# A change to a kernel

A Trainium2 kernel in raw Bass for eight cores. Each change is traced through the code before it is run; then its result is given, and at the end why.

## The inputs

From the reference program:

~~~python
D_MODEL = 1024
BATCH = 8
SEQ = 2048
DEPTH = 1
DEC_BATCH = 128
DEC_SEQ = 8
PAST_LEN = 16384
PAGE_SIZE = 128
RET_HEADS = 4
RET_DK = D_MODEL // RET_HEADS
RET_DV = D_MODEL // RET_HEADS
RET_WIDTH = RET_HEADS * RET_DV
RET_CHUNK = 128
ROPE_BASE = 10000.0
CONV_DIM = D_MODEL
CONV_WIDTH = 3
MEM_LEN = 256
MEM_HEADS = 4
MEM_HEAD_DIM = D_MODEL // MEM_HEADS
MEM_WIDTH = MEM_HEADS * MEM_HEAD_DIM
N_BRANCH = 3
EPS = 1e-6
IN_SIZES = (RET_HEADS * RET_DK, RET_HEADS * RET_DK, RET_WIDTH, RET_WIDTH,
            CONV_DIM, CONV_DIM, CONV_DIM, CONV_DIM,
            MEM_WIDTH, MEM_WIDTH, N_BRANCH * D_MODEL)
IN_TOTAL = sum(IN_SIZES)
kernel_name = 'hybrid_retention_shortconv_memxattn_step'
def setup_inputs(seed: int = 0) -> dict:
    key = jax.random.key(seed)
    ks = jax.random.split(key, 24)
    f32 = jnp.float32
    nrm = lambda k, s, sc: jax.random.normal(k, s, f32) * sc
    return {
        'x_prompt': nrm(ks[0], (BATCH, SEQ, D_MODEL), 1.0),
        'x_sample': nrm(ks[1], (DEC_BATCH, DEC_SEQ, D_MODEL), 1.0),
        'state_ret': nrm(ks[2], (DEPTH, DEC_BATCH, RET_HEADS, RET_DK, RET_DV), 0.5),
        'state_conv': nrm(ks[3], (DEPTH, DEC_BATCH, CONV_WIDTH - 1, CONV_DIM), 1.0),
        'cache_mem_k': nrm(ks[4], (DEPTH, DEC_BATCH, MEM_LEN, MEM_HEADS, MEM_HEAD_DIM), 1.0),
        'cache_mem_v': nrm(ks[5], (DEPTH, DEC_BATCH, MEM_LEN, MEM_HEADS, MEM_HEAD_DIM), 1.0),
        'mem_prompt': nrm(ks[6], (BATCH, MEM_LEN, D_MODEL), 1.0),
        'norm_g': 1.0 + nrm(ks[7], (DEPTH, D_MODEL), 0.02),
        'w_in': nrm(ks[8], (DEPTH, D_MODEL, IN_TOTAL), D_MODEL ** -0.5),
        'b_gate': nrm(ks[9], (DEPTH, N_BRANCH * D_MODEL), 0.02),
        'ret_norm_g': 1.0 + nrm(ks[10], (DEPTH, RET_HEADS, RET_DV), 0.02),
        'conv_w': nrm(ks[11], (DEPTH, CONV_WIDTH, CONV_DIM), CONV_WIDTH ** -0.5),
        'conv_b': nrm(ks[12], (DEPTH, CONV_DIM), 0.02),
        'w_ret_o': nrm(ks[13], (DEPTH, RET_WIDTH, D_MODEL), RET_WIDTH ** -0.5),
        'w_conv_o': nrm(ks[14], (DEPTH, CONV_DIM, D_MODEL), CONV_DIM ** -0.5),
        'w_mem_o': nrm(ks[15], (DEPTH, MEM_WIDTH, D_MODEL), MEM_WIDTH ** -0.5),
        'w_out': nrm(ks[16], (DEPTH, D_MODEL, D_MODEL), D_MODEL ** -0.5),
        'mem_norm_g': 1.0 + nrm(ks[17], (DEPTH, D_MODEL), 0.02),
        'w_mem_kv': nrm(ks[18], (DEPTH, D_MODEL, 2 * MEM_WIDTH), D_MODEL ** -0.5),
        'final_norm_g': 1.0 + nrm(ks[19], (D_MODEL,), 0.02),
    }
~~~

## The kernel

This version passes the check below. Parts that the changes do not touch are left out, as marked.

~~~python
import contextlib
import numpy as np
import concourse.bass as bass
import concourse.mybir as mybir
from concourse.bass_utils import run_bass_kernel_spmd
F32 = mybir.dt.float32
BF16 = mybir.dt.bfloat16
AF = mybir.ActivationFunctionType
ALU = mybir.AluOpType
AX = mybir.AxisListType
NCORES = 8
D = 1024
# ... lines 13 to 16 left out
NT = LP + NS
# ... lines 18 to 21 left out
NSLOT = 4
# ... lines 23 to 35 left out
    def up(self, *key):
        return self._count(1, key)
    def dma(self, *key):
        return self._count(16, key)
    def at(self, *key):
        return self.sem, self.numbers[key] if self.final else self.numbers.get(key, 1)
# ... lines 42 to 75 left out
def _wblocks():
    blocks = []
    for c in range(8):
        blocks.append([("w_in", 4096 + q * 1024 + c * 128, 128, q * 128) for q in range(4)])
    for j in range(4):
        blocks.append([("w_conv_o", j * 256, 256, 0), ("w_in", 10240 + 1024 + j * 256, 256, 256)])
        blocks.append([("w_mem_kv", j * 512, 512, 0)])
    for h in range(4):
        blocks.append([("w_in", 8192 + h * 256, 256, 0), ("w_in", 9216 + h * 256, 256, 256)])
    for j in range(4):
        blocks.append([("w_mem_o", j * 256, 256, 0), ("w_in", 10240 + 2048 + j * 256, 256, 256)])
    for h in range(4):
        blocks.append([("w_in", h * 256, 256, 0), ("w_in", 1024 + h * 256, 256, 256)])
        blocks.append([("w_in", 2048 + h * 256, 256, 0), ("w_in", 3072 + h * 256, 256, 256)])
    for j in range(4):
        blocks.append([("w_ret_o", j * 256, 256, 0), ("w_in", 10240 + j * 256, 256, 256)])
# ... lines 92 to 94 left out
W_CONV, W_P1, W_KV, W_MEM, W_P2, W_RET, W_P0, W_OUT = 0, 8, 9, 16, 20, 24, 32, 36
# ... lines 96 to 103 left out
def sl(g):
    return slice(GROUPS[g][0], GROUPS[g][0] + GROUPS[g][1])
# ... lines 106 to 111 left out
def _program(numbers, final):
# ... lines 113 to 134 left out
    with contextlib.ExitStack() as es:
# ... lines 136 to 140 left out
        hT = sb("hT", [128, 8, NT], BF16)
        ob = sb("ob", [128, 8, NT], BF16)
        mgd = sb("mgd", [128, 8, NT], BF16)
        wsl = [sb("w%d" % i, [128, 8, 512], BF16) for i in range(NSLOT)]
        gaux = sb("gaux", [128, D])
        qdecS = sb("qdecS", [128, 4, 8])
        idf = sb("idf", [128, 128]); idb = sb("idb", [128, 128], BF16); ones = sb("ones", [128, 128], BF16)
        mhalf = sb("mhalf", [128, 8])
        epsb = sb("epsb", [128, 2])
        svec = sb("svec", [128, 64]); hbg = sb("hbg", [128, 24])
# ... lines 151 to 154 left out
        bank = [es.enter_context(nc.psum_tensor("bank%d" % i, [128, 512], F32)) for i in range(8)]
        bankh = [b[:].bitcast(BF16) for b in bank]
# ... lines 157 to 162 left out
        w_in = [tally("w_in%d" % i) for i in range(NSLOT)]
# ... lines 164 to 167 left out
        cv_mm = tally("cv_mm"); cu_out = tally("cu_out"); pre_out = tally("pre_out"); cv_out = tally("cv_out")
        halo = tally("halo"); tap1 = tally("tap1"); tap2 = tally("tap2", tap1); silu_out = tally("silu_out")
        cb_out = tally("cb_out"); ob_cv = tally("ob_cv"); tail_mm = tally("tail_mm"); tail_out = tally("tail_out")
# ... lines 171 to 175 left out
        y_mm = tally("y_mm"); gl_mm = tally("gl_mm"); gl_out = tally("gl_out"); y_out = tally("y_out"); merged = tally("merged")
        ring_in = [tally("ring_in%d" % i) for i in range(4)]
        mz = tally("mz")
        mq_mm = tally("mq_mm"); mq_out = tally("mq_out"); mg_mm = tally("mg_mm"); mg_th = tally("mg_th"); mg_out = tally("mg_out")
        sq_mm = tally("sq_mm"); sq_out = tally("sq_out"); sg_mm = tally("sg_mm"); sg_th = tally("sg_th")
        sc_sum = tally("sc_sum"); s_max = tally("s_max"); sgs_out = tally("sgs_out", s_max); s_exp = tally("s_exp"); s_rec = tally("s_rec", s_max); s_p = tally("s_p", s_max)
        sp_tr = tally("sp_tr"); sp_out = tally("sp_out", s_max); so_out = tally("so_out", s_max); sf_tr = tally("sf_tr"); sf_out = tally("sf_out")
# ... lines 183 to 229 left out
        qms = H(5120, 1024); pms = H(10752, 1024)
        kvf = [H(6144 + i * 1024, 2048) for i in range(4)]
        kvr = [v.rearrange("p (j c m) -> p j c m", j=4, c=2) for v in kvf]
        gs = [F(10240, 256), F(11296, 256)]; Ps = H(10496, 256); osb = H(10624, 256)
# ... lines 234 to 263 left out
        def diag(t, half):
            a = t[:, half * 512:(half + 1) * 512]
            return bass.AP(tensor=a.tensor, offset=a.offset, ap=[a.ap[0], [128, 4], [40, 4], [1, 8]])
        def four(a):
            return a.rearrange("p (j r t) -> p j r t", j=4, r=4)
        def xtile_src(t):
            return xp[t * 128:(t + 1) * 128, :] if t < 16 else xs
        def W(i):
            return wsl[i % NSLOT]
        items = [(c, g) for g in range(5) for c in range(2)] + [(c, g) for c in range(2, 8) for g in range(5)]
        inum = {item: i for i, item in enumerate(items)}
        def wait_w(pe, i):
            pe.wait_ge(*w_in[i % NSLOT].at(i))
        def mm8(pe, out, lhs, rhs):
            for k in range(8):
                ins = pe.matmul(out, lhsT=lhs(k), rhs=rhs(k), start=k == 0, stop=k == 7)
            return ins
        def tensor(pe):
# ... lines 282 to 288 left out
            pe.wait_ge(*dve_const.at('idb'))
            for t in range(4):
                pe_xt(pe, t)
            evac = [cu_out, pre_out, cb_out, silu_out]
            for i, (c, g) in enumerate(items):
# ... lines 294 to 303 left out
                for x, off in enumerate((0, 256, 128, 384)):
# ... lines 305 to 307 left out
                    mm8(pe, bank[q % 6][:, 0:n], lambda k: w[:, k, off:off + 128], lambda k: hT[:, k, sl(g)]).then_inc(*cv_mm.up(i, x))
# ... lines 309 to 318 left out
                    if g == 3 and 3 <= c < 5 and x == 1:
# ... lines 320 to 325 left out
                        for k in range(8):
                            ins = pe.transpose(out=bankh[6 + t][:, k * 128:(k + 1) * 128], in_=memb[t][:, k * 128:(k + 1) * 128], identity=idb[:])
# ... lines 328 to 333 left out
        def pe_xt(pe, t):
            pe.wait_ge(*x_norm.at(t))
            if t >= 2:
                pe.wait_ge(*(x_hi if t % 2 else x_lo).at(t - 2))
            for k in range(8):
                ins = pe.transpose(out=bankh[6 + t % 2][:, k * 128:(k + 1) * 128], in_=hb[t % 4][:, k * 128:(k + 1) * 128], identity=idb[:])
            ins.then_inc(*x_tr.up(t))
        def pe_tails(pe):
            pe.wait_ge(*tail_in.at(7, 1))
            for x in range(2):
                pe.wait_ge(*m_out.at(x))
# ... lines 345 to 350 stand in the diff
                if b == 1 and q == 3:
                    pe_tails(pe)
                if b == 1 and q % 10 == 9:
                    pe_memkv(pe, q // 10)
        def pe_pgroup(pe, b, q):
            j, c, g = q // 10, q // 5 % 2, q % 5
            n = width(g)
            i = W_P1 + 2 * j if b == 1 else W_P2 + j
            w = W(i)
            if q % 10 == 0:
                wait_w(pe, i)
            if q < 5:
                if b == 1:
                    pe.wait_ge(*ob_cv.at(35 + g))
# ... lines 365 to 371 stand in the diff
                    pe.wait_ge(*mg_out.at(15, 1))
                elif q == 1:
                    pe.wait_ge(*at_exp.at(15, 3))
                else:
# ... lines 376 to 383 stand in the diff
            if j == 0:
                pe.wait_ge(*m_out.at(1))
                pe.wait_ge(*tail_out.at(1))
            for x in range(2):
                n = j * 2 + x
                if n >= 2:
                    pe.wait_ge(*kv_stg.at(n - 2))
                o = bank[6 + x]
                if j < 2:
                    for c2 in range(2):
                        c = x * 2 + c2
                        ins = mm8(pe, o[:, c2 * 256:c2 * 256 + 256], lambda k: w[:, k, c * 128:(c + 1) * 128], lambda k: memT[:, k, :])
                else:
                    ins = mm8(pe, o[:], lambda k: memT[:, k, x * 128:(x + 1) * 128], lambda k: w[:, k, :])
                ins.then_inc(*kv_mm.up(n))
        def pe_mproj(pe, n):
            if n == 0:
                pe.wait_ge(*y_out.at(1, 39))
            elif n == 1:
# ... lines 403 to 413 left out
        def pe_mq(pe, i):
# ... lines 415 to 417 left out
            for d in range(2):
                o = pe_mproj(pe, mnum['q', (i, d)])
                mm8(pe, o[:], lambda k: w[:, k, d * 128:(d + 1) * 128], lambda k: hT[:, k, sl(g)]).then_inc(*mq_mm.up(i, d))
        def pe_mg(pe, i, e):
# ... lines 422 to 424 left out
            mm8(pe, o[:], lambda k: w[:, k, 256 + e * 128:256 + (e + 1) * 128], lambda k: hT[:, k, sl(g)]).then_inc(*mg_mm.up(i, e))
        def pe_quad(pe, h, L):
            s = L % 4
            G = h * 8 + L
            pe.wait_ge(*ring_in[G % 4].at(G))
            src = qms if L < 4 else pms
            if L == 0:
                pe.wait_ge(*sq_out.at(h))
                if h > 0:
                    pe.wait_ge(*so_out.at(h - 1))
                else:
                    pe.wait_ge(*kv_stg.at(7))
            if L == 4:
                pe.wait_ge(*sp_out.at(h))
                pe.wait_ge(*s_exp.at(h))
            for ch in range(2):
                for j in range(4):
                    ins = pe.matmul(bank[7][32 * j:32 * j + 32, 0:256], lhsT=src[:, ch * 512 + (4 * j + s) * 32:ch * 512 + (4 * j + s) * 32 + 32],
                                    rhs=kvr[G % 4][:, j, ch, :], start=s == 0 and ch == 0, stop=s == 3 and ch == 1)
            ins.then_inc(*sc_sum.up(h, L))
        def pe_msq(pe, h):
            w = W(W_MEM + h)
            o = pe_mproj(pe, mnum['sq', (h,)])
            for d in range(2):
                ins = mm8(pe, o[:, d * 128:d * 128 + 128], lambda k: w[:, k, d * 128:(d + 1) * 128], lambda k: hT[:, k, LP:NT])
            ins.then_inc(*sq_mm.up(h))
            o = pe_mproj(pe, mnum['sg', (h,)])
            mm8(pe, o[:, 0:256], lambda k: hT[:, k, LP:NT], lambda k: w[:, k, 256:512]).then_inc(*sg_mm.up(h))
        def pe_mem(pe):
# ... lines 454 to 457 left out
            for i in range(16):
# ... lines 459 to 461 left out
                pe.wait_ge(*mq_out.at(i, 1))
                if i == 0:
                    pe.wait_ge(*y_out.at(1, 39))
                    pe.wait_ge(*kv_sb.at(7))
                for x in range(2):
                    if i > 0:
                        pe.wait_ge(*at_exp.at(i - 1, 2 * x + 1))
                    for c in (2 * x, 2 * x + 1):
                        for d in range(2):
                            ins = pe.matmul(bank[2 + x][:, (c % 2) * 256:(c % 2) * 256 + 256], lhsT=mq[i % 2][:, d * 512 + c * 128:d * 512 + c * 128 + 128],
# ... lines 472 to 477 stand in the diff
                if last:
                    pe_pgroup(pe, 2, 0)
                    pe_pgroup(pe, 2, 1)
                    pe_quad(pe, h, 6)
                pe.wait_ge(*at_p.at(i, 3))
                if g == 0 and h > 0:
                    pe.wait_ge(*sf_out.at(h - 1))
                if i > 0:
                    pe.wait_ge(*pt_out.at(i - 1))
                else:
                    pe.wait_ge(*kv_stg.at(6))
                for m in range(2):
                    for c in range(4):
                        ins = pe.transpose(out=bankh[6][:, m * 512 + c * 128:m * 512 + (c + 1) * 128],
                                           in_=mp[i % 2][:, c * 256 + m * 128:c * 256 + (m + 1) * 128], identity=idb[:])
                ins.then_inc(*pt_tr.up(i))
                if not last:
# ... lines 495 to 506 stand in the diff
                    pe_quad(pe, h, 7)
                pe.wait_ge(*pt_out.at(i))
                for e in range(2):
                    if i > 0:
                        pe.wait_ge(*av_out.at(i - 1, e))
                    for m in range(2):
                        ins = pe.matmul(bank[4 + e][:], lhsT=Vp[:, m, h * 256 + e * 128:h * 256 + (e + 1) * 128], rhs=mpt[i % 2][:, m * 512:m * 512 + 512],
# ... lines 514 to 521 stand in the diff
            pe.wait_ge(*pt_out.at(4 * h + 3))
            for e in range(2):
                ins = pe.transpose(out=bankh[6][:, e * 128:(e + 1) * 128], in_=osb[:, e * 128:(e + 1) * 128], identity=idb[:])
            ins.then_inc(*sf_tr.up(h))
        def pe_qk(pe, s, x, d):
            h, g = s // 4, s % 4
            w = W(W_RET + 2 * h)
            if x == 0 and d == 0:
                if g == 0:
                    wait_w(pe, W_RET + 2 * h)
                if s == 0:
# ... lines 533 to 537 left out
            ins = mm8(pe, bank[2 * x + d][:], lambda k: w[:, k, x * 256 + d * 128:x * 256 + (d + 1) * 128], lambda k: hT[:, k, sl(g)])
            if d == 1:
                ins.then_inc(*r_mm.up(s, x))
        def pe_vg(pe, s, c):
            h, g = s // 4, s % 4
            w = W(W_RET + 2 * h + 1)
            if g == 0 and c == 0:
                wait_w(pe, W_RET + 2 * h + 1)
            if c % 2 == 0:
                pe.wait_ge(*r_prod.at(s, c // 2, 3))
            mm8(pe, bank[c][:], lambda k: hT[:, k, g * 512 + c * 128:g * 512 + (c + 1) * 128], lambda k: w[:, k, :]).then_inc(*vg_mm.up(s, c))
        def pe_kt(pe, s):
# ... lines 550 to 552 left out
            for c in range(4):
                for d in range(2):
                    ins = pe.transpose(out=bankh[4][:, c * 256 + d * 128:c * 256 + (d + 1) * 128], in_=rk[:, d * 512 + c * 128:d * 512 + (c + 1) * 128], identity=idb[:])
# ... lines 556 to 562 left out
        def pe_st(pe, s, c):
            if c == 0:
                pe.wait_ge(*v_out.at(s, 3))
                pe.wait_ge(*kt_out.at(s, 3))
            elif c == 1:
                pe.wait_ge(*rs_out.at(s))
            else:
                pe.wait_ge(*st_out.at(s, c - 2))
            for d in range(2):
                ins = pe.matmul(bank[4 + c % 2][:, d * 256:(d + 1) * 256], lhsT=kdt[:, c, d * 128:(d + 1) * 128], rhs=vtm[:, c, :], start=True, stop=True)
            ins.then_inc(*st_mm.up(s, c))
# ... lines 574 to 589 left out
        def pe_ot(pe, s):
            pe.wait_ge(*o_norm.at(s))
            pe.wait_ge(*ss_new.at(4 * s + 3))
            for e in range(2):
                for c in range(4):
                    ins = pe.transpose(out=bankh[7][:, e * 512 + c * 128:e * 512 + (c + 1) * 128], in_=onb[:, c, e * 128:(e + 1) * 128], identity=idb[:])
            ins.then_inc(*ot_tr.up(s))
        def pe_sample(pe, n):
# ... lines 598 to 613 left out
            elif b == 0:
# ... lines 615 to 620 left out
        def pe_sqk(pe, h):
            w = W(W_RET + 2 * h)
            pe.wait_ge(*rg_silu.at(4 * h, 0))
            for x in range(2):
                for d in range(2):
                    ins = mm8(pe, bank[0][:, x * 256 + d * 128:x * 256 + (d + 1) * 128], lambda k: w[:, k, x * 256 + d * 128:x * 256 + (d + 1) * 128],
                              lambda k: hT[:, k, LP:NT])
            ins.then_inc(*sr_mm.up(h))
        def pe_svg(pe, h):
            w = W(W_RET + 2 * h + 1)
            pe.wait_ge(*rg_silu.at(4 * h, 1))
            mm8(pe, bank[1][:, 0:256], lambda k: hT[:, k, LP:NT], lambda k: w[:, k, 0:256])
            for e in range(2):
                ins = mm8(pe, bank[1][:, 256 + e * 128:256 + (e + 1) * 128], lambda k: w[:, k, 256 + e * 128:256 + (e + 1) * 128], lambda k: hT[:, k, LP:NT])
# ... lines 635 to 640 left out
        def pe_skt(pe, h):
            if h > 0:
                pe.wait_ge(*ot_out.at(4 * h - 1, 1))
            for d in range(2):
                ins = pe.transpose(out=bankh[7][:, d * 128:(d + 1) * 128], in_=rS[:, d, 1, :], identity=idb[:])
# ... lines 646 to 651 left out
        def pe_ret(pe):
            for s in range(16):
                h, g = s // 4, s % 4
                pe_qk(pe, s, 0, 0)
                if s > 0:
                    pe_st(pe, s - 1, 2)
# ... lines 658 to 660 left out
                if s > 0:
                    pe_st(pe, s - 1, 3)
# ... lines 663 to 675 left out
                    pe_sqk(pe, h)
                pe_vg(pe, s, 2)
                if s > 0:
                    pe_sample(pe, 4 * s - 2)
                pe_kt(pe, s)
                pe_vg(pe, s, 3)
                if s > 0:
                    pe_sample(pe, 4 * s - 1)
                if g == 0:
                    pe_svg(pe, h)
# ... lines 686 to 694 stand in the diff
                n = width(g)
                for c in range(8):
                    q = g * 8 + c
                    w = W(W_P0 + c // 2)
                    if g == 0 and c % 2 == 0:
                        wait_w(pe, W_P0 + c // 2)
                    if c == 0:
                        pe.wait_ge(*(ot_out.at(12 + g, 1) if g < 4 else sx_ob.at(3, 1)))
                    if q < 2:
                        pe.wait_ge(*rg_silu.at(15, 3))
# ... lines 705 to 707 left out
                    mm8(pe, bank[b][:, 0:n], lambda k: w[:, k, (c % 2) * 128:(c % 2) * 128 + 128], lambda k: ob[:, k, sl(g)]).then_inc(*y_mm.up(0, q))
                    mm8(pe, bank[b + 1][:, 0:n], lambda k: w[:, k, 256 + (c % 2) * 128:256 + (c % 2) * 128 + 128], lambda k: hT[:, k, sl(g)]).then_inc(*gl_mm.up(0, q))
                    if g == 0:
                        if c < 2:
                            pe_st(pe, 15, 2 + c)
# ... lines 713 to 720 left out
                    elif c % 2 and g < 4 and 4 * g + c // 2 >= 6:
# ... lines 722 to 724 left out
        def pe_final(pe, t):
# ... lines 726 to 732 left out
            for j in range(2):
                if t >= 2:
                    pe.wait_ge(*f_add.at(t - 2, j))
                mm8(pe, bank[4 + 2 * (t % 2) + j][:], lambda k: mgd[:, k, t * 128:(t + 1) * 128], lambda k: wo[j][:, k, :]).then_inc(*f_mm.up(t, j))
        def wait_wo(pe, j):
            pe.wait_ge(*wo_in.at(1))
        def scalar(act):
            act.wait_ge(*pool_const.at())
            for t in range(4):
                act_xsq(act, t)
            act_xlo(act, 0)
            act_xlo(act, 2)
            act.wait_ge(*dve_const.at('svec'))
            for i, (c, g) in enumerate(items):
                n = width(g)
                def v3(a):
# ... lines 749 to 756 stand in the diff
                    act.activation(out=memb[t], in_=memx[t], func=AF.Square, scale=1.0 / 32, accum_out=ssb[:, 16 + t:17 + t]).then_inc(*m_sq.up(t))
                act.wait_ge(*cv_mm.at(i, 0))
                if i >= 2:
                    act.wait_ge(*pre_out.at(i - 2))
                act.copy(out=t_cu[i % 2][:, 0:n], in_=bank[q % 6][:, 0:n]).then_inc(*cu_out.up(i))
                if i == 0:
                    act_xsq(act, 4)
                    act_xsq(act, 5)
                act.wait_ge(*pre_out.at(i))
                if i >= 3:
                    act.wait_ge(*ob_cv.at(i - 3))
# ... lines 768 to 773 stand in the diff
            act_mem(act)
            act_project(act, 2, 2)
            act_ret(act)
            act_last(act)
        def act_xsq(act, t):
            act.wait_ge(*x_in[t % 6].at(t))
            if t > 0:
                act.wait_ge(*x_sq.at(t - 1))
            if t >= 6:
                act.wait_ge(*x_var.at(t - 6))
            act.activation(out=xjunk, in_=xbuf[t % 6], func=AF.Square, scale=1.0 / 32, accum_out=ssb[:, t % 6:t % 6 + 1]).then_inc(*x_sq.up(t))
        def act_xstat(act, i):
            for t in (2 * i + 6, 2 * i + 7):
                if t < NTILE:
                    act_xsq(act, t)
        def act_xlo(act, t):
            act.wait_ge(*x_tr.at(t))
# ... lines 791 to 797 stand in the diff
                    for x in range(2):
                        n = q // 10 * 2 + x
                        act.wait_ge(*kv_sb.at(n))
                        if n >= 2:
                            act.wait_ge(*o_kv[x].at(n - 2))
                        act.copy(out=stg[x], in_=bank[6 + x][:]).then_inc(*kv_stg.up(n))
        def act_pgroup(act, b, q):
            n = width(q % 5)
            act.wait_ge(*gl_mm.at(b, q))
            if q >= 4:
# ... lines 808 to 814 stand in the diff
                if i >= 2:
                    act.wait_ge(*at_mm.at(i - 2, 1))
                act.activation(out=mq[i % 2][:, d * 512:d * 512 + 512], in_=bank[mnum['q', (i, d)] % 2][:], func=AF.Copy, scale=1.0 / 16).then_inc(*mq_out.up(i, d))
        def act_mg(act, i, e):
            act.wait_ge(*mg_mm.at(i, e))
            if i >= 2:
                act.wait_ge(*av_out.at(i - 2, e))
            elif i == 1:
                act.wait_ge(*o_kv[e].end())
            act.activation(out=mg[(i % 2) * 2 + e], in_=bank[mnum['g', (i, e)] % 2][:], func=AF.Tanh, scale=0.5).then_inc(*mg_th.up(i, e))
        def act_msq(act, h):
            act.wait_ge(*sq_mm.at(h))
            act.wait_ge(*mz.at())
            if h > 0:
                act.wait_ge(*sc_sum.at(h - 1, 3))
            for d in range(2):
                ins = act.activation(out=diag(qms, d), in_=four(bank[mnum['sq', (h,)] % 2][:, d * 128:d * 128 + 128]), func=AF.Copy, scale=1.0 / 16)
# ... lines 832 to 835 left out
            act.activation(out=gs[h % 2], in_=bank[mnum['sg', (h,)] % 2][:, 0:256], func=AF.Tanh, scale=0.5).then_inc(*sg_th.up(h))
        def act_mem(act):
# ... lines 838 to 842 left out
            for i in range(16):
# ... lines 844 to 846 left out
                for c in range(4):
# ... lines 848 to 851 left out
                    act.activation(out=mp[i % 2][:, c * 256:(c + 1) * 256], in_=bank[2 + c // 2][:, (c % 2) * 256:(c % 2) * 256 + 256], func=AF.Exp,
                                   bias=nmx[i % 2][:, c:c + 1], scale=1.0, accum_out=rdx[i % 2][:, c:c + 1]).then_inc(*at_exp.up(i, c))
                if i < 15:
                    act_mq(act, i + 1)
                    act_mg(act, i + 1, 0)
                    if g == 2:
                        act.wait_ge(*s_max.at(h))
                        act.activation(out=Ps, in_=bank[7][:, 0:256], func=AF.Exp, bias=nm_s, scale=1.0, accum_out=rd_s).then_inc(*s_exp.up(h))
# ... lines 860 to 869 left out
        def act_sfin(act, h):
            act.wait_ge(*sf_tr.at(h))
            act.copy(out=ob[:, h * 2:h * 2 + 2, LP:NT], in_=bankh[6][:, 0:256].rearrange("p (c t) -> p c t", c=2)).then_inc(*sf_out.up(h))
# ... lines 873 to 882 left out
        def act_squares(act, s):
            for c in range(4):
# ... lines 885 to 887 left out
                act.activation(out=scr[c % 2], in_=bank[4 + c // 2][:, (c % 2) * 256:(c % 2) * 256 + 256], func=AF.Square, scale=1.0 / 16,
# ... lines 889 to 897 left out
        def act_kt(act, s):
# ... lines 899 to 903 left out
            for c in range(4):
                act.activation(out=kdt[:, c, :], in_=bankh[4][:, c * 256:(c + 1) * 256], func=AF.Copy, scale=kdecC[:, s // 4:s // 4 + 1]).then_inc(*kt_out.up(s, c))
        def act_ot(act, s):
            h, g = s // 4, s % 4
            act.wait_ge(*ot_tr.at(s))
            for e in range(2):
                act.activation(out=ob[:, h * 2 + e, sl(g)], in_=bankh[7][:, e * 512:(e + 1) * 512], func=AF.Copy, scale=gretT[:, h * 2 + e:h * 2 + e + 1]).then_inc(*ot_out.up(s, e))
        def act_ssq(act, h):
# ... lines 912 to 916 left out
            for e in range(2):
                act.activation(out=sxq[:, e * 128:(e + 1) * 128], in_=bank[6][:, e * 128:(e + 1) * 128], func=AF.Square, scale=1.0 / 16).then_inc(*sx_sq.up(h, e))
        def act_sroot(act, h):
# ... lines 920 to 922 left out
            act.activation(out=srs, in_=bank[6][:, 256:384], func=AF.Sqrt, bias=epsb[:, 0:1], scale=1.0).then_inc(*sx_root.up(h))
# ... lines 924 to 932 left out
        def act_ret(act):
            for s in range(16):
# ... lines 935 to 943 left out
                if g == 1:
# ... lines 945 to 947 left out
                    act.copy(out=ktS, in_=bankh[7][:, 0:256]).then_inc(*kts_out.up(h))
# ... lines 949 to 964 left out
        def act_last(act):
# ... lines 966 to 968 left out
            for g in range(5):
                n = width(g)
                for c in range(8):
                    q = g * 8 + c
                    act.wait_ge(*gl_mm.at(0, q))
                    if q >= 4:
                        act.wait_ge(*y_out.at(0, q - 4))
                    elif q == 0:
                        act.wait_ge(*r_rot.at(15, 1, 1))
                    act.activation(out=u_gl[q % 4][:, 0:n], in_=bank[2 * (q % 2) + 1][:, 0:n], func=AF.Tanh, bias=hbg[:, c:c + 1], scale=0.5).then_inc(*gl_out.up(0, q))
# ... lines 979 to 990 left out
                    elif c % 2 and g < 4 and 4 * g + c // 2 >= 6:
# ... lines 992 to 994 left out
        def act_final(act, t):
# ... lines 996 to 998 left out
            elif t == 0:
# ... lines 1000 to 1002 left out
            act.activation(out=fsq[t % 2], in_=fx[t % 6], func=AF.Square, scale=1.0 / 32, accum_out=ssb[:, 24 + t % 6:25 + t % 6]).then_inc(*f_sq.up(t))
        def vector(dve):
            dve.wait_ge(*c_in.at('ident'))
            dve.tensor_copy(out=idb[:], in_=idf[:]).then_inc(*dve_const.up('idb'))
# ... lines 1007 to 1009 left out
            dve.tensor_scalar(out=hbg[:], in0=bg, scalar1=0.5, scalar2=None, op0=ALU.mult).then_inc(*dve_const.up('svec'))
# ... lines 1011 to 1021 left out
            for i, (c, g) in enumerate(items):
# ... lines 1023 to 1047 left out
                dve.tensor_tensor(out=cur, in0=v3(bank[(q + 1) % 6][:, 0:n]), in1=v3(t_cu[i % 2][:, 0:n]), op=ALU.mult).then_inc(*pre_out.up(i))
# ... lines 1049 to 1064 left out
                if g == 3 and 3 <= c < 5:
                    t = c - 3
                    dve.wait_ge(*m_tr.at(t))
                    dve.tensor_copy(out=memT[:, :, t * 128:(t + 1) * 128], in_=bankh[6 + t].rearrange("p (k t) -> p k t", k=8)).then_inc(*m_out.up(t))
# ... lines 1069 to 1072 left out
                dve.tensor_tensor(out=tc, in0=bank[(q + 2) % 6][:, 0:n], in1=tc, op=ALU.mult).then_inc(*cb_out.up(i))
# ... lines 1074 to 1083 left out
        def dve_xhi(dve, t):
            dve.wait_ge(*x_tr.at(t))
            dve.tensor_copy(out=hT[:, :, t * 128:(t + 1) * 128], in_=bankh[7].rearrange("p (k t) -> p k t", k=8)).then_inc(*x_hi.up(t))
# ... lines 1087 to 1092 left out
                if b == 1 and q % 10 == 9:
                    j = q // 10
                    for x in range(2):
                        n = j * 2 + x
                        dve.wait_ge(*kv_mm.at(n))
                        if j < 2:
                            ch = j * 4 + x * 2
                            dve.tensor_copy(out=KT[:, ch:ch + 2, :], in_=bank[6 + x][:].rearrange("p (c m) -> p c m", c=2)).then_inc(*kv_sb.up(n))
                        else:
                            dve.tensor_copy(out=Vp[:, x, (j - 2) * 512:(j - 1) * 512], in_=bank[6 + x][:]).then_inc(*kv_sb.up(n))
# ... lines 1103 to 1109 stand in the diff
                dve.scalar_tensor_tensor(out=mgd[:, c, sl(g)], in0=t_gl[q % 4][:, 0:n], scalar=1.0, in1=y, op0=ALU.add, op1=ALU.mult).then_inc(*y_out.up(b, q))
            else:
                if q >= 2:
                    dve.wait_ge(*merged.at(b, q - 2))
                dve.scalar_tensor_tensor(out=t_y2[q % 2][:, 0:n], in0=t_gl2[q % 4][:, 0:n], scalar=1.0, in1=y, op0=ALU.add, op1=ALU.mult).then_inc(*y_out.up(b, q))
        def dve_mg(dve, i, e):
            t = mg[(i % 2) * 2 + e]
            dve.wait_ge(*mg_th.at(i, e))
            dve.scalar_tensor_tensor(out=t, in0=t, scalar=1.0, in1=bank[mnum['g', (i, e)] % 2][:], op0=ALU.add, op1=ALU.mult).then_inc(*mg_out.up(i, e))
        def dve_msg(dve, h):
            dve.wait_ge(*sg_th.at(h))
            dve.scalar_tensor_tensor(out=gs[h % 2], in0=gs[h % 2], scalar=1.0, in1=bank[mnum['sg', (h,)] % 2][:, 0:256], op0=ALU.add, op1=ALU.mult).then_inc(*sgs_out.up(h))
        def dve_mem(dve):
# ... lines 1123 to 1125 left out
            for i in range(16):
# ... lines 1127 to 1145 left out
                dve.tensor_copy(out=mpt[i % 2], in_=bankh[6]).then_inc(*pt_out.up(i))
                if i < 15:
                    dve_mg(dve, i + 1, 1)
                    if g == 3:
                        dve_msg(dve, h + 1)
                if i == 15:
                    dve_pgroup(dve, 2, 0)
                    dve_pgroup(dve, 2, 1)
                if g == 2:
                    dve.wait_ge(*s_exp.at(h))
# ... lines 1156 to 1168 stand in the diff
                    if h > 0:
                        dve.wait_ge(*sf_tr.at(h - 1))
                    dve.tensor_tensor(out=osb, in0=bank[7][:, 0:256], in1=gs[h % 2], op=ALU.mult).then_inc(*so_out.up(h))
                for e in range(2):
                    dve.wait_ge(*av_mm.at(i, e))
                    dve.wait_ge(*mg_out.at(i, e))
# ... lines 1175 to 1180 stand in the diff
        def dve_state(dve, s, c):
            h, k = s // 4, (s % 4) * 4 + c
            dve.wait_ge(*st_mm.at(s, c))
            if k >= 2:
                dve.wait_ge(*(st_bf.at(s, c - 2) if c >= 2 else st_bf.at(s - 1, c + 2)))
            elif k == 0 and h > 0:
                dve.wait_ge(*st_bf.at(s - 1, 2))
            elif k == 1 and h > 0:
                dve.wait_ge(*o_nrp.at(h - 1))
            if k == 0:
# ... lines 1191 to 1277 left out
        def dve_last(dve):
            for g in range(5):
                n = width(g)
                for c in range(8):
                    q = g * 8 + c
                    dve.wait_ge(*gl_out.at(0, q))
# ... lines 1284 to 1296 left out
                    elif c % 2 and g < 4 and 4 * g + c // 2 >= 6:
# ... lines 1298 to 1315 left out
        def w_load(pool, i):
            if i >= NBLK:
                return
            if i >= NSLOT:
                pool.wait_ge(*w_last(i - NSLOT))
            pool.dma_start(out=wsl[i % NSLOT][:].rearrange("p k n -> p (k n)"), in_=wb[i]).then_inc(*w_in[i % NSLOT].dma(i))
        def w_last(i):
            if i < W_P1:
                return cv_mm.at(inum[i, 4], 3)
            if i < W_MEM:
                j = (i - W_P1) // 2
                return gl_mm.at(1, j * 10 + 9) if (i - W_P1) % 2 == 0 else kv_mm.at(j * 2 + 1)
# ... lines 1328 to 1330 left out
            if i < W_RET:
                return gl_mm.at(2, (i - W_P2) * 10 + 9)
            if i < W_P0:
                s = (i - W_RET) // 2 * 4 + 3
                return r_mm.at(s, 1) if (i - W_RET) % 2 == 0 else vg_mm.at(s, 3)
            assert False
        def ring_fill(pool, G):
            if G >= 32:
                return
            if G >= 4:
                pool.wait_ge(*sc_sum.at((G - 4) // 8, (G - 4) % 8))
            h, L = G // 8, G % 8
            pool.dma_start(out=kvf[G % 4], in_=(cmk if L < 4 else cmv)[h, L % 4]).then_inc(*ring_in[G % 4].dma(G))
        def gpsimd(pool):
# ... lines 1345 to 1349 left out
            w_load(pool, 0)
            for t in range(4):
                pool_xrstd(pool, t)
            w_load(pool, 1)
            for i, (c, g) in enumerate(items):
# ... lines 1355 to 1360 left out
                        if items[i - 4][1] == 3:
                            pool.wait_ge(*tail_in.at(items[i - 4][0], 0))
                    pool.memset(pre[i % 4][:, 0:2], 0.0).then_inc(*halo.up(i))
                elif g < 4:
                    p = inum[c, g - 1]
                    pool.wait_ge(*pre_out.at(p))
                    pool.tensor_copy(out=pre[i % 4][:, 0:2], in_=pre[p % 4][:, 512:514]).then_inc(*halo.up(i))
                else:
                    if c >= 2:
                        pool.wait_ge(*tap2.at(inum[c - 2, 4]))
# ... lines 1371 to 1377 stand in the diff
                    t = c - 2
                    s = ssb[:, 16 + t:17 + t]
                    pool.wait_ge(*m_sq.at(t))
                    pool.tensor_scalar(out=s, in0=s, scalar1=EPS, scalar2=None, op0=ALU.add).then_inc(*m_var.up(t))
                    pool.wait_ge(*m_var.at(t))
                    pool.tensor_tensor(out=s, in0=s, in1=mhalf[:, 0:1], op=ALU.pow).then_inc(*m_rstd.up(t))
                if i in (3, 5):
                    w_load(pool, (i + 1) // 2)
                if g == 3:
                    pool.wait_ge(*pre_out.at(i))
                    pool.tensor_copy(out=tl[:, c, 0:2], in_=pre[i % 4][:, 512:514]).then_inc(*tail_in.up(c, 0))
                elif g == 4:
                    pool.wait_ge(*pre_out.at(i))
                    pool.tensor_copy(out=tl[:, c, 2:34].rearrange("p (b r) -> p b r", r=2), in_=preS[c % 2][:, :, 8:10]).then_inc(*tail_in.up(c, 1))
                pool.wait_ge(*cb_out.at(i))
                pool.wait_ge(*silu_out.at(i))
                pool.tensor_tensor(out=ob[:, c, sl(g)], in0=t_cv[i % 3][:, 0:n], in1=t_th[i % 3][:, 0:n], op=ALU.mult).then_inc(*ob_cv.up(i))
                if g == 4:
                    w_load(pool, c + NSLOT)
            for j in range(4):
                w_load(pool, W_P1 + 2 * j + NSLOT)
                w_load(pool, W_KV + 2 * j + NSLOT)
                if j == 0:
# ... lines 1401 to 1403 left out
                    pool.memset(pms, 0.0).then_inc(*mz.up())
                ring_fill(pool, j)
            for i in range(16):
# ... lines 1407 to 1411 left out
                if g == 2:
                    w_load(pool, W_MEM + h + NSLOT)
# ... lines 1414 to 1424 left out
        def pool_project(pool, w0):
            b = 2
            for j in range(4):
                for c in range(2):
                    for g in range(5):
                        q = (j * 2 + c) * 5 + g
                        n = width(g)
                        m = mgd[:, j * 2 + c, sl(g)]
                        pool.wait_ge(*y_out.at(b, q))
                        pool.tensor_tensor(out=m, in0=t_y2[q % 2][:, 0:n], in1=m, op=ALU.add).then_inc(*merged.up(b, q))
                w_load(pool, w0 + j + NSLOT)
        def pool_rot(pool, s, x):
# ... lines 1437 to 1442 left out
            elif x == 0:
# ... lines 1444 to 1458 left out
        def pool_kdm(pool, m):
            h = m // 4
            if m % 4 == 0:
                pool.wait_ge(*kts_out.at(h))
                if h == 0:
                    pool.wait_ge(*hc_in.at())
            if m > 0:
                pool.wait_ge(*sk_mm.at(4 * m - 1))
            pool.tensor_tensor(out=kdmall, in0=ktS.unsqueeze(1).to_broadcast([128, 4, 256]),
                               in1=rmd[:, 4 * m:4 * m + 4].unsqueeze(2).to_broadcast([128, 4, 256]), op=ALU.mult).then_inc(*kd_out.up(m))
# ... lines 1469 to 1476 left out
        def pool_sob(pool, h):
            for e in range(2):
                pool.wait_ge(*sx_norm.at(h, e))
                pool.tensor_tensor(out=ob[:, h * 2 + e, LP:NT], in0=snorm[:, e * 128:(e + 1) * 128], in1=sgate[h % 2][:, e * 128:(e + 1) * 128],
                                   op=ALU.mult).then_inc(*sx_ob.up(h, e))
        def pool_ret(pool):
            for s in range(16):
                h, g = s // 4, s % 4
                if s > 0 and g != 1:
                    pool_kdm(pool, s - 1)
                pool_rot(pool, s, 0)
                if g == 1:
                    pool_kdm(pool, s - 1)
# ... lines 1490 to 1492 left out
                if g == 1 and h > 0:
                    pool_sob(pool, h - 1)
                pool.wait_ge(*r_rot.at(s, 0, 1))
                if g == 0:
                    pool.wait_ge(*qdec_in.at(h))
                if s > 0:
                    pool.wait_ge(*o_mm.at(s - 1, 1))
                pool.tensor_tensor(out=rqd.rearrange("p (x t) -> p x t", t=128), in0=rq.rearrange("p (x t) -> p x t", t=128),
                                   in1=qdecC[h % 2].unsqueeze(1).to_broadcast([128, 8, 128]), op=ALU.mult).then_inc(*qd_out.up(s))
                if g == 0:
# ... lines 1503 to 1513 stand in the diff
                    q = g * 8 + c
                    m = mgd[:, c, sl(g)]
                    pool.wait_ge(*y_out.at(0, q))
                    pool.tensor_tensor(out=m, in0=u_y[q % 4][:, 0:n], in1=m, op=ALU.add).then_inc(*merged.up(0, q))
                    if g == 0 and c == 4:
                        for j in range(2):
                            pool.wait_ge(*sx_mm.at(63))
                            if j == 0:
                                pool.wait_ge(*ss_new.at(63))
                                for i in range(6):
# ... lines 1524 to 1530 left out
                        pool_frstd(pool, 4 * g + c // 2 - 6)
            for t in range(10, NTILE):
                pool_frstd(pool, t)
        def sync(sp):
            sp.dma_start(out=qdecS[:].rearrange("p h i -> p (h i)"), in_=c_qdecS.rearrange("h i -> (h i)").partition_broadcast(128)).then_inc(*c_in.dma('qdecS'))
            sp.dma_start(out=svt[0:24, :], in_=b_gate.rearrange("(j p) -> j p", p=128)).then_inc(*c_in.dma('bg'))
            sp.dma_start(out=svt[24:32, :], in_=conv_b.rearrange("(c p) -> c p", p=128)).then_inc(*c_in.dma('cb'))
            sp.dma_start(out=svt[32:40, :], in_=ret_norm_g.rearrange("(c p) -> c p", p=128)).then_inc(*c_in.dma('rg'))
            sp.dma_start(out=svt[40:64, :], in_=conv_w.rearrange("t (c p) -> (t c) p", p=128)).then_inc(*c_in.dma('cw'))
            sp.dma_start(out=idf[:], in_=c_ident).then_inc(*c_in.dma('ident'))
            sp.dma_start(out=grow, in_=norm_g.rearrange("(o d) -> o d", o=1)).then_inc(*g_in.dma('x'))
# ... lines 1542 to 1547 stand in the diff
            sp.wait_ge(*x_norm.at(NTILE - 1))
            sp.dma_start(out=gaux[:], in_=mem_norm_g.partition_broadcast(128)).then_inc(*g_in.dma('mem'))
            for t in range(2):
                sp.dma_start(out=memx[t], in_=memp[t * 128:(t + 1) * 128, :]).then_inc(*m_in[t].dma(t))
            sp.wait_ge(*tail_out.at(0))
            sp.wait_ge(*tail_out.at(1))
            sp.dma_start(out=ncp, in_=tst[0:2, :]).then_inc(*o_nc.dma('p'))
            sp.dma_start(out=ncs, in_=tst[2:34, :]).then_inc(*o_nc.dma('s'))
            for n in range(8):
                j, x = n // 2, n % 2
                sp.wait_ge(*kv_stg.at(n))
# ... lines 1559 to 1566 left out
            sp.wait_ge(*sc_sum.at(3, 7))
# ... lines 1568 to 1619 left out
        def cos_sin(sp, s):
            if s >= 2:
                sp.wait_ge(*r_prod.at(s - 2, 1, 3))
            sp.dma_start(out=csb[s % 2][:, 0:512], in_=c_cos[:, sl(s % 4)]).then_inc(*cs_in[s % 2].dma(s, 'cos'))
            sp.dma_start(out=csb[s % 2][:, 512:1024], in_=c_sin[:, sl(s % 4)]).then_inc(*cs_in[s % 2].dma(s))
# ... lines 1625 to 1638 left out
def kernel(x_prompt, x_sample, state_ret, state_conv, cache_mem_k, cache_mem_v, mem_prompt,
           norm_g, w_in, b_gate, ret_norm_g, conv_w, conv_b, w_ret_o, w_conv_o, w_mem_o,
# ... lines 1641 to 1645 left out
    shared = {
# ... lines 1647 to 1649 left out
        "wb": _pack_weights({"w_in": f(w_in).reshape(D, 13312), "w_ret_o": f(w_ret_o).reshape(D, D),
# ... lines 1651 to 1682 left out
~~~

## The check

Each version is built for the chip and then run in the instruction-level simulator with its race detector on. The run must end, and the outputs must be finite and agree with the reference within bounds. A version can fail by a data race, a semaphore race, a deadlock, NaN or inf, wrong values, a read of memory that it has not written, or a refusal by the build. The simulator fills memory that was never written with NaN and refuses most reads of bytes that still belong to an earlier tile.

## Change 1, to the kernel above

~~~diff
--- before.py
+++ after.py
@@ -345,6 +345,8 @@
                 for c in range(4):
                     ins = pe.matmul(bank[6 + x][0:34, c * 128:(c + 1) * 128], lhsT=tl[:, 4 * x + c, :], rhs=idf[:, :], start=True, stop=True)
                 ins.then_inc(*tail_mm.up(x))
+        def pbank(b, q, x=0):
+            return bank[(2 * q + x + (4 if b == 1 else 0)) % 6]
         def pe_project(pe, b, q0=0):
             for q in range(q0, 40):
                 pe_pgroup(pe, b, q)
@@ -365,7 +367,9 @@
                 else:
                     pe.wait_ge(*(av_out.at(12 + g, 1) if g < 4 else sf_out.at(3)))
             if q < 3:
-                if b == 1:
+                if b == 1 and q < 2:
+                    pe.wait_ge(*(pre_out.at(39) if q else silu_out.at(38)))
+                elif b == 1:
                     pe.wait_ge(*silu_out.at(39))
                     pe.wait_ge(*cb_out.at(39))
                 elif q == 0:
@@ -376,8 +380,8 @@
                     pe.wait_ge(*av_out.at(15, 1))
             else:
                 pe.wait_ge(*y_out.at(b, q - 3))
-            mm8(pe, bank[(2 * q) % 6][:, 0:n], lambda k: w[:, k, c * 128:(c + 1) * 128], lambda k: ob[:, k, sl(g)]).then_inc(*y_mm.up(b, q))
-            mm8(pe, bank[(2 * q + 1) % 6][:, 0:n], lambda k: w[:, k, 256 + c * 128:256 + (c + 1) * 128], lambda k: hT[:, k, sl(g)]).then_inc(*gl_mm.up(b, q))
+            mm8(pe, pbank(b, q)[:, 0:n], lambda k: w[:, k, c * 128:(c + 1) * 128], lambda k: ob[:, k, sl(g)]).then_inc(*y_mm.up(b, q))
+            mm8(pe, pbank(b, q, 1)[:, 0:n], lambda k: w[:, k, 256 + c * 128:256 + (c + 1) * 128], lambda k: hT[:, k, sl(g)]).then_inc(*gl_mm.up(b, q))
         def pe_memkv(pe, j):
             wait_w(pe, W_KV + 2 * j)
             w = W(W_KV + 2 * j)
@@ -472,6 +476,9 @@
                                             rhs=KT[:, h * 2 + d, :], start=d == 0, stop=d == 1)
                     ins.then_inc(*at_mm.up(i, x))
                 last = i == 15
+                if g == 3:
+                    pe_quad(pe, h, 4)
+                    pe_quad(pe, h, 5)
                 if not last:
                     pe_mq(pe, i + 1)
                     pe_mg(pe, i + 1, 0)
@@ -495,12 +502,7 @@
                     pe_mg(pe, i + 1, 1)
                     if g == 3:
                         pe_msq(pe, h + 1)
-                    if g == 2:
-                        pe.wait_ge(*s_p.at(h))
-                        for m in range(2):
-                            ins = pe.transpose(out=bankh[7][:, 512 + m * 128:512 + (m + 1) * 128], in_=Ps[:, m * 128:(m + 1) * 128], identity=idb[:])
-                        ins.then_inc(*sp_tr.up(h))
-                    else:
+                    if g != 2:
                         pe_quad(pe, h, 2 * g)
                         pe_quad(pe, h, 2 * g + 1)
                 else:
@@ -514,8 +516,10 @@
                                         start=m == 0, stop=m == 1)
                     ins.then_inc(*av_mm.up(i, e))
                 if g == 2:
-                    pe_quad(pe, h, 4)
-                    pe_quad(pe, h, 5)
+                    pe.wait_ge(*s_p.at(h))
+                    for m in range(2):
+                        ins = pe.transpose(out=bankh[7][:, 512 + m * 128:512 + (m + 1) * 128], in_=Ps[:, m * 128:(m + 1) * 128], identity=idb[:])
+                    ins.then_inc(*sp_tr.up(h))
             pe_sfin(pe, 3)
         def pe_sfin(pe, h):
             pe.wait_ge(*so_out.at(h))
@@ -686,9 +690,9 @@
                 pe_sc(pe, s)
                 if g == 0:
                     pe_ssc(pe, h)
+                pe_st(pe, s, 0)
                 if s > 0:
                     pe_ot(pe, s - 1)
-                pe_st(pe, s, 0)
                 pe_st(pe, s, 1)
         def pe_last(pe):
             for g in range(5):
@@ -749,8 +753,6 @@
                     return a if g < 4 else a.rearrange("p (b t) -> p b t", t=8)
                 cur = pre[i % 4][:, 2:514] if g < 4 else preS[c % 2][:, :, 2:10]
                 q = 4 * i
-                if i > 0:
-                    act_xstat(act, i - 1)
                 if g == 1 and 2 <= c < 4:
                     t = c - 2
                     act.wait_ge(*m_in[t].at(t))
@@ -768,6 +770,7 @@
                 act.activation(out=v3(t_cv[i % 3][:, 0:n]), in_=cur, func=AF.Identity, bias=cbias[:, c:c + 1], scale=cw[:, 2, c:c + 1]).then_inc(*cv_out.up(i))
                 if i < 7:
                     act_xlo(act, 2 * i + 4)
+                act_xstat(act, i)
                 act.wait_ge(*cv_mm.at(i, 3))
                 act.activation(out=t_th[i % 3][:, 0:n], in_=bank[(q + 3) % 6][:, 0:n], func=AF.Silu).then_inc(*silu_out.up(i))
             act_project(act, 1)
@@ -791,7 +794,7 @@
             act.copy(out=hT[:, :, t * 128:(t + 1) * 128], in_=bankh[6].rearrange("p (k t) -> p k t", k=8)).then_inc(*x_lo.up(t))
         def act_project(act, b, q0=0):
             if b == 1:
-                act.wait_ge(*ob_cv.at(39))
+                act.wait_ge(*ob_cv.at(38))
             for q in range(q0, 40):
                 act_pgroup(act, b, q)
                 if b == 1 and q % 10 == 9:
@@ -808,7 +811,7 @@
                 act.wait_ge(*y_out.at(b, q - 4))
             col = b * 8 + q // 5
             t = t_gl[q % 4] if b == 1 else t_gl2[q % 4]
-            act.activation(out=t[:, 0:n], in_=bank[(2 * q + 1) % 6][:, 0:n], func=AF.Tanh, bias=hbg[:, col:col + 1], scale=0.5).then_inc(*gl_out.up(b, q))
+            act.activation(out=t[:, 0:n], in_=pbank(b, q, 1)[:, 0:n], func=AF.Tanh, bias=hbg[:, col:col + 1], scale=0.5).then_inc(*gl_out.up(b, q))
         def act_mq(act, i):
             for d in range(2):
                 act.wait_ge(*mq_mm.at(i, d))
@@ -1103,7 +1106,7 @@
         def dve_pgroup(dve, b, q):
             c, g = q // 5, q % 5
             n = width(g)
-            y = bank[(2 * q) % 6][:, 0:n]
+            y = pbank(b, q)[:, 0:n]
             dve.wait_ge(*gl_out.at(b, q))
             dve.wait_ge(*y_mm.at(b, q))
             if b == 1:
@@ -1156,13 +1159,6 @@
                     dve.reciprocal(out=rd_s, in_=rd_s).then_inc(*s_rec.up(h))
                     dve.wait_ge(*s_rec.at(h))
                     dve.tensor_scalar(out=Ps, in0=Ps, scalar1=rd_s, scalar2=0.5, op0=ALU.mult, op1=ALU.mult).then_inc(*s_p.up(h))
-                    dve.wait_ge(*sp_tr.at(h))
-                    dve.wait_ge(*mz.at())
-                    if h > 0:
-                        dve.wait_ge(*sc_sum.at(h - 1, 7))
-                    for m in range(2):
-                        ins = dve.tensor_copy(out=diag(pms, m), in_=four(bankh[7][:, 512 + m * 128:512 + (m + 1) * 128]))
-                    ins.then_inc(*sp_out.up(h))
                 if g == 3:
                     dve.wait_ge(*sc_sum.at(h, 7))
                     dve.wait_ge(*sgs_out.at(h))
@@ -1175,6 +1171,14 @@
                     if i == 0:
                         dve.wait_ge(*y_mm.at(1, 39))
                     dve.tensor_tensor(out=ob[:, h * 2 + e, sl(g)], in0=bank[4 + e][:], in1=mg[(i % 2) * 2 + e], op=ALU.mult).then_inc(*av_out.up(i, e))
+                if g == 2:
+                    dve.wait_ge(*sp_tr.at(h))
+                    dve.wait_ge(*mz.at())
+                    if h > 0:
+                        dve.wait_ge(*sc_sum.at(h - 1, 7))
+                    for m in range(2):
+                        ins = dve.tensor_copy(out=diag(pms, m), in_=four(bankh[7][:, 512 + m * 128:512 + (m + 1) * 128]))
+                    ins.then_inc(*sp_out.up(h))
                 if g == 1:
                     dve.wait_ge(*sc_sum.at(h, 3))
                     dve.tensor_reduce(out=nm_s, in_=bank[7][:, 0:256], axis=AX.X, op=ALU.max, negate=True).then_inc(*s_max.up(h))
@@ -1371,7 +1375,7 @@
                     elif c == 0:
                         pool.wait_ge(*sc_out.at())
                     pool.tensor_copy(out=preS[c % 2][:, :, 0:2], in_=scT[:, c, :].rearrange("p (b r) -> p b r", r=2)).then_inc(*halo.up(i))
-                for t in (2 * i + 4, 2 * i + 5):
+                for t in (2 * i + 6, 2 * i + 7) if i else (4, 5, 6, 7):
                     if t < NTILE:
                         pool_xrstd(pool, t)
                 if g == 1 and 2 <= c < 4:
@@ -1503,11 +1507,10 @@
                     pool_srot(pool, h)
                 if h > 0 and g in (1, 2):
                     w_load(pool, W_RET + 2 * h - 3 + g + NSLOT)
-                if s == 15:
-                    w_load(pool, W_RET + 6 + NSLOT)
         def pool_last(pool):
+            pool_kdm(pool, 15)
+            w_load(pool, W_RET + 6 + NSLOT)
             w_load(pool, W_RET + 7 + NSLOT)
-            pool_kdm(pool, 15)
             for g in range(5):
                 n = width(g)
                 for c in range(8):
@@ -1542,6 +1545,8 @@
             for t in range(NTILE):
                 if t >= 6:
                     sp.wait_ge(*x_norm.at(t - 6))
+                elif t == 4:
+                    sp.wait_ge(*w_in[0].at(0))
                 sp.dma_start(out=xbuf[t % 6], in_=xtile_src(t)).then_inc(*x_in[t % 6].dma(t))
                 if t == 8:
                     sp.dma_start(out=sctm, in_=sconv).then_inc(*sc_in.dma())
~~~

### Trace

1. Hunks in order.
- `pbank` is new: bank (2q + x + 4) % 6 for b = 1, (2q + x) % 6 for b = 2.
- `pe_pgroup` waits: for b = 1, q = 0 waits `silu_out.at(38)` alone, q = 1 waits `pre_out.at(39)`, q = 2 keeps the old pair.
- Both `mm8` outputs use `pbank`.
- `pe_mem`: quads 4 and 5 move from the end of g = 2 to the start of g = 3. The `sp_tr` transposes into bank 7 move behind the av matmuls.
- `pe_ret`: `pe_st(s, 0)` goes ahead of `pe_ot(s - 1)`.
- ACT: `act_xstat(i)` replaces `act_xstat(i - 1)` and sits later in the item. The project gate drops to `ob_cv.at(38)`. Tanh reads `pbank`.
- DVE: `y` reads `pbank`; the `sp_out` copies move behind `av_out`.
- Pool: tile index 2i+6, with 4..7 at i = 0; `pool_kdm(15)` moves before two weight loads.
- SP: x tile 4 waits for `w_in[0].at(0)`.

2. `pbank` users. For b = 1: q = 0 gives banks 4, 5; q = 1 gives 0, 1; q = 2 gives 2, 3; q = 3 gives 4, 5 again; q = 39 gives (78+4) % 6 = 4, 5. PE, ACT (x = 1) and DVE (x = 0) all use the same function, so the producer and readers agree. For q >= 3, `y_out.at(b, q - 3)` covers the reuse: DVE waits `gl_out` before it, so the tanh read is covered too.

3. What occupied those banks last? The conv loop places item i, part x, at position 4i + x, bank position % 6, with `evac = [cu_out, pre_out, cb_out, silu_out]`.
- Item 39: positions 156..159, banks 0, 1, 2, 3.
- Item 38: positions 152..155, banks 2, 3, 4, 5.
So bank 4 last held item 38 x = 2, read by DVE in `in0=bank[(q + 2) % 6]` with q = 152: 154 % 6 = 4, incrementing `cb_out.up(38)`. Bank 5 held item 38 x = 3, read by the Silu that raises `silu_out(38)`.

4. q = 1: banks 0 and 1 need `cu_out(39)` and `pre_out(39)`. The pre_out operation reads `t_cu`, the product of the cu_out copy, and the wait on `pre_out.at(39)` thus covers both. q = 2: banks 2 and 3 need `cb_out(39)` and `silu_out(39)`; both are waited. These two close.

5. q = 0: does anything order PE's write to bank 4 behind `cb_out(38)`? Printed waits before the first `mm8` are the weight wait for block 8, `ob_cv.at(35)`, and `silu_out.at(38)`.
- Block 8 is loaded by Pool after item c = 4, g = 4, far earlier than item 38.
- `ob_cv(35)` follows `cb_out(35)` only.
- `silu_out(38)`: on ACT the item waits `cv_mm(38, 0)`, `pre_out(38)`, `ob_cv(35)`, issues `cv_out(38)`, waits `cv_mm(38, 3)`, then Silu. None of these is `cb_out(38)`.
- On DVE, `cb_out(38)` comes after `pre_out(38)` in the same iteration, so `pre_out(38)` says nothing about it.

6. Could item 39's own matmuls have brought the wait? The bank-reuse lines inside the x loop are left out. Reuse at distance six needs positions 150..153 for item 39: `cb_out(37)`, `silu_out(37)`, `cu_out(38)`, `pre_out(38)`. None of those needs is `cb_out(38)`, because item 39 does not use bank 4. The old code reached bank 4 only at q = 2, after `cb_out.at(39)`; the new q = 0 reaches it with that wait deferred to q = 2.

7. Is the overlap real in time? After `pre_out(38)` ACT runs `cv_out(38)` and Silu, about two passes of 512 columns. DVE's cb multiply takes `tc` as an input, filtered data that starts from `cv_out(38)`; the tap lines are left out, but two tallies `tap1`, `tap2` stand between. Silu then tends to finish first, and PE starts writing bank 4 with DVE still reading or yet to read it. The Trainium skill's PSUM page says TensorE writing and VectorE reading one bank and quadrant is an error, not arbitrated. So bank 4 is overwritten under a read, without ordering.

8. Project gate `ob_cv.at(38)`: `t_gl` may share bytes with item 39's buffers; the allocations are left out, so this stays open.

9. Memory attention. At g = 2, PE does av matmuls, then waits `s_p(h)`; DVE raises `s_p` before its av work, so no cycle appears. DVE raises `av_out`, then waits `sp_tr(h)`, which PE issues after the av matmuls. At g = 3, `pe_quad(h, 4)` waits `sp_out(h)` and `s_exp(h)`; both belong to the preceding iteration. Quads 6 and 7 still follow 5, also at i = 15, so `start` at s = 0 and `stop` at s = 3 keep their order. The transposes use fp32 columns 256..383 of bank 7, apart from scores in 0..255. This closes.

10. Prologue. At i = 0 ACT squares 4, 5, then 6, 7; Pool's `pool_xrstd` takes 4..7. `act_xsq(6)` needs `x_var(0)` and x tile 6, which needs `x_norm(0)`: both early. At i = 1 both handle 8, 9; at the end the `t < NTILE` guards apply. SP's wait on `w_in[0].at(0)` depends on Pool's first load, issued before any tile-4 need. The DVE normalisation lines are left out, so a cycle through them cannot be excluded, though none shows.

11. Retention. `pe_st(s, 0)` waits `kt_out(s, 3)` before `pe_ot(s - 1)`; ACT's order of `act_kt` and `act_ot` is left out. `pool_kdm(15)` needs `sk_mm(59)`, issued in the s = 15 body before `pe_last`, so the delayed weight loads do not feed it.

12. Weighing: step 5 is a missing order on every schedule, met at the change from conv to projection, before attention and retention run. The open points in steps 8, 10 and 11 rest on unseen lines. The forecast is a data race on PSUM bank 4 between PE's q = 0 projection matmul and DVE's item 38 cb multiply.

Verdict before the run: it fails with a data race (chance of passing: 5 in 100).

### Result

The version failed with a data race.

~~~text
PsumBankConflict: PSUM bank conflict (core 0): PE WRITE(bank4) and the earlier DVE READ(bank4) both use PSUM bank 4, partitions 0-31, and nothing orders them: the earlier instruction is DVE instruction #191 and engine PE is only synchronized with DVE instructions through #188.
Prior Instruction I-11500 : DVE TensorTensor out=[dt.float32@work_set+2048:[[17408, 128], [1, 512]]] in=[dt.float32@bank4_set:[[512, 128], [1, 512]], dt.float32@work_set+2048:[[17408, 128], [1, 512]]] op=AluOpType.mult  update:S[cb_out]++1
Current Instruction I-1706 :  PE Matmult out=[dt.float32@bank4_set:[[512, 128], [1, 512]]] in=[dt.bfloat16@ob_set:[[17408, 128], [1, 512]], dt.bfloat16@w0_set:[[4096, 128], [1, 128]]] start_tensor_calc=True stop_tensor_calc=False tile_size=(128, 128) tile_position=(0, 0) 
~~~

## Trying a fix

Step 5 found this fault: the earlier DVE instruction #191, which raises `cb_out`, reads bank4, while PE is synchronized with DVE only through #188 when it writes there. Projection q = 0 needs `cb_out.at(38)` beside `silu_out.at(38)`; q = 1 and q = 2 are covered.

~~~diff
--- before.py
+++ after.py
@@ -370,4 +370,6 @@
                 if b == 1 and q < 2:
                     pe.wait_ge(*(pre_out.at(39) if q else silu_out.at(38)))
+                    if q == 0:
+                        pe.wait_ge(*cb_out.at(38))
                 elif b == 1:
                     pe.wait_ge(*silu_out.at(39))
~~~

Both readers of item 38's last two banks now precede PE's writes to banks 4 and 5. The wait adds no cycle, since the conv work of item 38 needs nothing from the projection. A second fault may show: the gate `ob_cv.at(38)` may be unsafe unless the left-out layout keeps `t_gl` off item 39's buffers, and the retention order of `pe_ot` against `act_kt` rests on unseen lines. These keep the chance below certainty. Chance of passing: 77 in 100.

The patched version failed with a data race.

~~~text
RaceCondition: Single-core race (core 0)
WRITE(work) without proper synchronization with prior op READ(work) which is Pool instruction #153, but this WRITE is only synchronized with Pool instructions through #151.
Prior Instruction I-13678 :  PL TensorTensor out=[dt.bfloat16@ob_set+17280:[[17408, 128], [1, 128]]] in=[dt.float32@work_set+1024:[[17408, 128], [1, 128]], dt.float32@work_set+2560:[[17408, 128], [1, 128]]] op=AluOpType.mult  update:S[ob_cv]++1
Current Instruction I-9097 : ACT Activation out=[dt.float32@work_set+1024:[[17408, 128], [1, 512]]] in=[dt.float32@bank3_set:[[512, 128], [1, 512]], dt.float32@hbg_set+8:[[24, 128], [1, 1]], 0.5, 0] func=ActivationFunctionType.Tanh  update:S[gl_out]++1
~~~

### A second try, on top of the first

The bank4 fault is gone, and another that it hid now shows: the data race left open in step 8. Pool #153 raises `ob_cv`; its output at ob_set+17280 is 7 * 2176 + 2048, so it is item 39, and it reads `t_cv[0]` at work_set+1024. ACT writes those bytes while synchronized with Pool only through #151. Its source is bank3, and 2q + 1 + 4 gives 3 modulo 6 at q = 2, so `t_gl[2]` shares bytes with `t_cv[0]`. The change set this off by lowering the gate from `ob_cv.at(39)` to `ob_cv.at(38)`. ACT must have `ob_cv.at(39)` before the q = 2 tanh. Placing it there keeps the early start of q = 0 and q = 1. Their buffers likely overlay `t_cu`, whose last reader `pre_out.at(39)` orders PE's q = 1 matmuls.

~~~diff
--- before.py
+++ after.py
@@ -810,4 +810,6 @@
             n = width(q % 5)
             act.wait_ge(*gl_mm.at(b, q))
+            if b == 1 and q == 2:
+                act.wait_ge(*ob_cv.at(39))
             if q >= 4:
                 act.wait_ge(*y_out.at(b, q - 4))
~~~

The new wait orders the q = 2 tanh, and every later ACT write, after Pool's last conv product. Pool needs only `cb_out.at(39)`, `silu_out.at(39)` and the tail copy for it, none of which waits for projection, so no cycle arises. The wait adds no count to any tally. What remains open is later: the ring fills on Pool against the moved quads, and the retention order of `pe_st` and `pe_ot` over left-out lines. Chance of passing: 82 in 100.

The patched version passed the check.

The run confirms both waits together: the version passes, though it was not run on a chip. They cure the two races. What is given up is part of the overlap, since the tanh of q = 2 waits for Pool's last conv product. That q = 0 and q = 1 write over `t_cu` is a guess at left-out lines.

## Why change 1 failed

The deciding rule, in the Trainium skill's PSUM page, is that TensorE and VectorE must not use one bank and quadrant at the same time. The chip does not arbitrate: if the two overlap, it raises `PSUM_COLLISION` and reads return wrong data. Before the change, q = 0, 1 and 2 all waited for `silu_out.at(39)` and `cb_out.at(39)`, and bank 4 was first written at q = 2. The change gave bank 4 to q = 0 and left that step `silu_out.at(38)` alone, which does not order PE after DVE's item 38 read of the bank.

The second fault is a write after a read in SBUF. ACT and Pool run in parallel and are ordered only by semaphores, so a buffer placed over `t_cv[0]` may be rewritten only after Pool's last read of it. The gate `ob_cv.at(39)` at the head of `act_project` gave that order to every b = 1 tanh. With `ob_cv.at(38)` nothing reached the last conv product: `silu_out.at(39)` and `cb_out.at(39)`, which PE awaits at q = 2, are inputs to that product and not its completion.

The trace in hindsight. Step 5 decided the first run, with the bank arithmetic of step 3. The second run settled the doubt of step 8: the early gate was unsafe, at q = 2. Step 12 named that step among its open points but forecast the PSUM race alone.

One side remark is false: step 5's "`ob_cv(35)` follows `cb_out(35)` only". Pool also waits for `silu_out.at(i)`, so it follows `silu_out(35)` as well; neither reaches item 38, and the finding stands. Step 1 is loose: in the diff, quads 4 and 5 sit behind the score matmuls that raise `at_mm`, not at the very start of g = 3. In step 9 the separate columns of bank 7 do not keep two engines apart, since the rule goes by bank and quadrant; the waits on `s_exp`, `s_p`, `sp_tr` and `sp_out` do.

Step 7's timing was a guess and was not needed. Steps 10 and 11 rested on left-out lines. The patched version leaves the code of steps 9 to 11 as the change made it, and its pass shows no fault there in the simulator.

To carry over. When a change rotates PSUM banks and splits one shared wait into waits per step, list for each step the last reader of every bank and every SBUF buffer it writes, on every engine, and check that a wait reaches that reader; a later Silu on ACT does not prove that DVE has finished the neighbouring bank, and a product's inputs being ready does not prove that Pool has read them.
